# Weight panel loading in the projection phase: DMA granularity, its completion semaphore, and the landing counts of the splits that follow

A Trainium2 kernel in raw Bass, reviewed for correctness before it was run.

## The reference

~~~python
import math, functools
import jax, jax.numpy as jnp
from jax import lax
import numpy as np
D_MODEL = 1024
BATCH = 1
SEQ = 512
DEPTH = 1
DEC_BATCH = 8
DEC_SEQ = 4
PAST_LEN = 1024
PAGE_SIZE = 128
D_A = D_MODEL // 2
G_A = 4
C_G = D_A // G_A
CHUNK = 128
HEAD_DIM = 64
H_G = 8
GROUPS = ((128, 1), (512, 4), (2048, 16))
N_GROUPS = 3
N_HEADS_B = H_G * N_GROUPS
D_QKV = N_HEADS_B * HEAD_DIM
D_B_OUT = H_G * HEAD_DIM
N_KEYS = 129
SUB_BLOCK = 128
ROT_DIM = HEAD_DIM // 4
ROPE_THETA = 500000.0
D_FF = 4 * D_MODEL
D_PLE = 256
D_IN = 2 * D_A + 3 * D_QKV + 2 * D_MODEL
EPS = 1e-6
NEG = -1e30
kernel_name = "gated_gmlp_dilated_attn_decoder_step"
def _rmsnorm(x, g):
    xf = x.astype(jnp.float32)
    y = xf * lax.rsqrt(jnp.mean(xf * xf, axis=-1, keepdims=True) + EPS) * g.astype(jnp.float32)
    return y.astype(x.dtype)
def _rotary(x, pos):
    half = ROT_DIM // 2
    inv = ROPE_THETA ** (-jnp.arange(half, dtype=jnp.float32) * 2.0 / ROT_DIM)
    ang = pos.astype(jnp.float32)[:, None] * inv[None, :]
    cos = jnp.cos(ang)[:, None, :]
    sin = jnp.sin(ang)[:, None, :]
    x1 = x[..., :half].astype(jnp.float32)
    x2 = x[..., half:ROT_DIM].astype(jnp.float32)
    rot = jnp.concatenate([x1 * cos - x2 * sin, x2 * cos + x1 * sin], axis=-1).astype(x.dtype)
    return jnp.concatenate([rot, x[..., ROT_DIM:]], axis=-1)
def _chunk_mix_prompt(u, v, w_s, b_s):
    B, S, _ = u.shape
    ws = jnp.tril(w_s.astype(jnp.float32))
    vc = v.astype(jnp.float32).reshape(B, S // CHUNK, CHUNK, G_A, C_G)
    mix = jnp.einsum('gts,bcsgd->bctgd', ws, vc) + b_s.astype(jnp.float32).T[None, None, :, :, None]
    return (u.astype(jnp.float32) * mix.reshape(B, S, D_A)).astype(u.dtype)
def _chunk_mix_sample(u, v, w_s, b_s):
    B, T, _ = u.shape
    ws = jnp.tril(w_s.astype(jnp.float32))[:, :T, :T]
    vc = v.astype(jnp.float32).reshape(B, T, G_A, C_G)
    mix = jnp.einsum('gts,bsgd->btgd', ws, vc) + b_s.astype(jnp.float32)[:, :T].T[None, :, :, None]
    return (u.astype(jnp.float32) * mix.reshape(B, T, D_A)).astype(u.dtype)
def _dilated_group_prompt(q, k, v, d):
    B, S, H, Dh = q.shape
    span = SUB_BLOCK * d
    L = -(-S // span) * span
    nb = L // span
    def to_blocks(t):
        t = jnp.pad(t.astype(jnp.float32), ((0, 0), (0, L - S), (0, 0), (0, 0)))
        t = t.reshape(B, L // d, d, H, Dh).transpose(0, 2, 1, 3, 4)
        return t.reshape(B, d, nb, SUB_BLOCK, H, Dh)
    def with_prev(t):
        prev = jnp.pad(t[:, :, :-1], ((0, 0), (0, 0), (1, 0), (0, 0), (0, 0), (0, 0)))
        return jnp.concatenate([prev, t], axis=3)
    qb = to_blocks(q)
    kk = with_prev(to_blocks(k))
    vv = with_prev(to_blocks(v))
    s = jnp.einsum('brnqhd,brnkhd->brnhqk', qb, kk) / math.sqrt(Dh)
    i = jnp.arange(SUB_BLOCK)[:, None]
    j = jnp.arange(2 * SUB_BLOCK)[None, :]
    rel = SUB_BLOCK + i - j
    band = (rel >= 0) & (rel <= N_KEYS - 1)
    exists = (jnp.arange(nb)[:, None, None] > 0) | (j >= SUB_BLOCK)[None]
    mask = (band[None] & exists)[None, None, :, None]
    s = jnp.where(mask, s, NEG)
    m = jnp.max(s, axis=-1, keepdims=True)
    e = jnp.exp(s - m)
    den = jnp.sum(e, axis=-1, keepdims=True)
    o = jnp.einsum('brnhqk,brnkhd->brnhqd', e, vv) / den
    lse = (m + jnp.log(den))[..., 0]
    o = o.transpose(0, 1, 2, 4, 3, 5).reshape(B, d, L // d, H, Dh)
    o = o.transpose(0, 2, 1, 3, 4).reshape(B, L, H, Dh)[:, :S]
    lse = lse.transpose(0, 1, 2, 4, 3).reshape(B, d, L // d, H)
    lse = lse.transpose(0, 2, 1, 3).reshape(B, L, H)[:, :S]
    return o, lse
def _dilated_group_sample(q, k, v, kv_buf, d):
    T = q.shape[1]
    Wb = kv_buf.shape[2]
    kk = jnp.concatenate([kv_buf[:, 0], k.astype(kv_buf.dtype)], axis=1)
    vv = jnp.concatenate([kv_buf[:, 1], v.astype(kv_buf.dtype)], axis=1)
    idx = Wb + jnp.arange(T)[:, None] - jnp.arange(N_KEYS)[None, :] * d
    valid = idx >= 0
    idx = jnp.maximum(idx, 0)
    kg = kk[:, idx].astype(jnp.float32)
    vg = vv[:, idx].astype(jnp.float32)
    s = jnp.einsum('bthd,btjhd->bhtj', q.astype(jnp.float32), kg) / math.sqrt(q.shape[-1])
    s = jnp.where(valid[None, None], s, NEG)
    m = jnp.max(s, axis=-1, keepdims=True)
    e = jnp.exp(s - m)
    den = jnp.sum(e, axis=-1, keepdims=True)
    o = jnp.einsum('bhtj,btjhd->bhtd', e, vg) / den
    lse = (m + jnp.log(den))[..., 0]
    new_buf = jnp.stack([kk[:, -Wb:], vv[:, -Wb:]], axis=1)
    return o.transpose(0, 2, 1, 3), lse.transpose(0, 2, 1), new_buf
def _combine(outs, lses, dtype):
    w = jax.nn.softmax(jnp.stack(lses, axis=0), axis=0)[..., None]
    o = jnp.sum(w * jnp.stack(outs, axis=0), axis=0)
    return o.reshape(*o.shape[:-2], D_B_OUT).astype(dtype)
def _dilated_prompt(q, k, v):
    S = q.shape[1]
    outs, lses, states = [], [], []
    for gi, (win, dil) in enumerate(GROUPS):
        sl = slice(gi * H_G, (gi + 1) * H_G)
        o, lse = _dilated_group_prompt(q[:, :, sl], k[:, :, sl], v[:, :, sl], dil)
        outs.append(o)
        lses.append(lse)
        wb = min(win, S)
        states.append(jnp.stack([k[:, S - wb:, sl], v[:, S - wb:, sl]], axis=1))
    return _combine(outs, lses, q.dtype), states
def _dilated_sample(q, k, v, bufs):
    outs, lses, states = [], [], []
    for gi, (win, dil) in enumerate(GROUPS):
        sl = slice(gi * H_G, (gi + 1) * H_G)
        o, lse, nb = _dilated_group_sample(q[:, :, sl], k[:, :, sl], v[:, :, sl], bufs[gi], dil)
        outs.append(o)
        lses.append(lse)
        states.append(nb)
    return _combine(outs, lses, q.dtype), states
def _layer(x, pe, pos, g_mix, w_in, g_v, w_s, b_s, g_q, g_k, w_oa, w_ob, w_o,
           g_ffn, w_ff1, w_ff2, g_ple, w_ple_gate, w_ple_proj, mix_a, mix_b):
    lead = x.shape[:-1]
    h = _rmsnorm(x, g_mix)
    z = h @ w_in
    cuts = [D_A, 2 * D_A, 2 * D_A + D_QKV, 2 * D_A + 2 * D_QKV, 2 * D_A + 3 * D_QKV,
            2 * D_A + 3 * D_QKV + D_MODEL]
    u, va, q, k, v, gate_a, gate_b = jnp.split(z, cuts, axis=-1)
    u = jax.nn.gelu(u)
    va = _rmsnorm(jax.nn.gelu(va), g_v)
    a = mix_a(u, va, w_s, b_s)
    q = _rotary(_rmsnorm(q.reshape(*lead, N_HEADS_B, HEAD_DIM), g_q), pos)
    k = _rotary(_rmsnorm(k.reshape(*lead, N_HEADS_B, HEAD_DIM), g_k), pos)
    v = v.reshape(*lead, N_HEADS_B, HEAD_DIM)
    b, kv_states = mix_b(q, k, v)
    merged = jax.nn.sigmoid(gate_a) * (a @ w_oa) + jax.nn.sigmoid(gate_b) * (b @ w_ob)
    x = x + merged @ w_o
    h2 = _rmsnorm(x, g_ffn)
    x = x + jnp.square(jax.nn.relu(h2 @ w_ff1)) @ w_ff2
    gate = jax.nn.sigmoid(_rmsnorm(x, g_ple) @ w_ple_gate)
    x = x + gate * (pe @ w_ple_proj)
    return x, kv_states, va
def setup_inputs(seed: int = 0) -> dict:
    key = jax.random.key(seed)
    ks = jax.random.split(key, 32)
    f32 = jnp.float32
    def nrm(k, shape, scale=1.0):
        return jax.random.normal(k, shape, f32) * scale
    def gain(k, shape):
        return 1.0 + 0.05 * jax.random.normal(k, shape, f32)
    out = {
        "x_prompt": nrm(ks[0], (BATCH, SEQ, D_MODEL)),
        "x_sample": nrm(ks[1], (DEC_BATCH, DEC_SEQ, D_MODEL)),
        "p_prompt": nrm(ks[2], (DEPTH, BATCH, SEQ, D_PLE)),
        "p_sample": nrm(ks[3], (DEPTH, DEC_BATCH, DEC_SEQ, D_PLE)),
        "cache_kv_w128": nrm(ks[4], (DEPTH, DEC_BATCH, 2, min(GROUPS[0][0], PAST_LEN), H_G, HEAD_DIM)),
        "cache_kv_w512": nrm(ks[5], (DEPTH, DEC_BATCH, 2, min(GROUPS[1][0], PAST_LEN), H_G, HEAD_DIM)),
        "cache_kv_w2048": nrm(ks[6], (DEPTH, DEC_BATCH, 2, min(GROUPS[2][0], PAST_LEN), H_G, HEAD_DIM)),
        "g_mix": gain(ks[7], (DEPTH, D_MODEL)),
        "w_in": nrm(ks[8], (DEPTH, D_MODEL, D_IN), D_MODEL ** -0.5),
        "g_v": gain(ks[9], (DEPTH, D_A)),
        "w_s": nrm(ks[10], (DEPTH, G_A, CHUNK, CHUNK), CHUNK ** -0.5),
        "b_s": 1.0 + 0.1 * nrm(ks[11], (DEPTH, G_A, CHUNK)),
        "g_q": gain(ks[12], (DEPTH, HEAD_DIM)),
        "g_k": gain(ks[13], (DEPTH, HEAD_DIM)),
        "w_oa": nrm(ks[14], (DEPTH, D_A, D_MODEL), D_A ** -0.5),
        "w_ob": nrm(ks[15], (DEPTH, D_B_OUT, D_MODEL), D_B_OUT ** -0.5),
        "w_o": nrm(ks[16], (DEPTH, D_MODEL, D_MODEL), D_MODEL ** -0.5),
        "g_ffn": gain(ks[17], (DEPTH, D_MODEL)),
        "w_ff1": nrm(ks[18], (DEPTH, D_MODEL, D_FF), D_MODEL ** -0.5),
        "w_ff2": nrm(ks[19], (DEPTH, D_FF, D_MODEL), D_FF ** -0.5),
        "g_ple": gain(ks[20], (DEPTH, D_MODEL)),
        "w_ple_gate": nrm(ks[21], (DEPTH, D_MODEL, D_MODEL), D_MODEL ** -0.5),
        "w_ple_proj": nrm(ks[22], (DEPTH, D_PLE, D_MODEL), D_PLE ** -0.5),
    }
    return out
def reference(x_prompt, x_sample, p_prompt, p_sample, cache_kv_w128, cache_kv_w512, cache_kv_w2048,
              g_mix, w_in, g_v, w_s, b_s, g_q, g_k, w_oa, w_ob, w_o,
              g_ffn, w_ff1, w_ff2, g_ple, w_ple_gate, w_ple_proj):
    S = x_prompt.shape[1]
    T = x_sample.shape[1]
    pos_p = jnp.arange(S, dtype=jnp.int32)
    pos_s = PAST_LEN + jnp.arange(T, dtype=jnp.int32)
    xp, xs = x_prompt, x_sample
    kvp = ([], [], [])
    kvs = ([], [], [])
    cvp, cvs = [], []
    for l in range(DEPTH):
        lw = (g_mix[l], w_in[l], g_v[l], w_s[l], b_s[l], g_q[l], g_k[l], w_oa[l], w_ob[l], w_o[l],
              g_ffn[l], w_ff1[l], w_ff2[l], g_ple[l], w_ple_gate[l], w_ple_proj[l])
        xp, st_p, va_p = _layer(xp, p_prompt[l], pos_p, *lw,
                                mix_a=_chunk_mix_prompt, mix_b=_dilated_prompt)
        bufs = (cache_kv_w128[l], cache_kv_w512[l], cache_kv_w2048[l])
        xs, st_s, va_s = _layer(xs, p_sample[l], pos_s, *lw,
                                mix_a=_chunk_mix_sample,
                                mix_b=functools.partial(_dilated_sample, bufs=bufs))
        for gi in range(N_GROUPS):
            kvp[gi].append(st_p[gi])
            kvs[gi].append(st_s[gi])
        cvp.append(va_p[:, S - CHUNK:])
        cvs.append(va_s)
    kv128_prompt = jnp.stack(kvp[0], axis=0)
    kv512_prompt = jnp.stack(kvp[1], axis=0)
    kv2048_prompt = jnp.stack(kvp[2], axis=0)
    kv128_sample = jnp.stack(kvs[0], axis=0)
    kv512_sample = jnp.stack(kvs[1], axis=0)
    kv2048_sample = jnp.stack(kvs[2], axis=0)
    chunk_v_prompt = jnp.stack(cvp, axis=0)
    chunk_v_sample = jnp.stack(cvs, axis=0)
    return (xp, xs, kv128_prompt, kv512_prompt, kv2048_prompt,
            kv128_sample, kv512_sample, kv2048_sample, chunk_v_prompt, chunk_v_sample)
_drawn_inputs = setup_inputs
def setup_inputs(seed=0):
    import zlib
    import numpy as np
    out = dict(_drawn_inputs(seed))
    spreads = {}
    factors = {'g_q': 8.0, 'g_ple': 23.658}
    for name, (base, spread) in spreads.items():
        noise = np.random.default_rng([zlib.crc32(name.encode()), seed]).standard_normal(out[name].shape)
        drawn = base * np.exp(spread * noise) if base else spread * noise
        out[name] = __import__('jax').numpy.asarray(drawn.astype(out[name].dtype))
    for name, factor in factors.items():
        out[name] = (out[name] * factor).astype(out[name].dtype)
    return out
~~~

## The kernel before

This version passed the check below.

Parts that the change does not touch are left out, as marked.

~~~python
import numpy as np
import concourse.bass as bass
from concourse import mybir
from contextlib import ExitStack
F32, F32R, BF16 = mybir.dt.float32, mybir.dt.float32r, mybir.dt.bfloat16
ALU, ACT, AX = mybir.AluOpType, mybir.ActivationFunctionType, mybir.AxisListType
D, SEQ, NB, T = 1024, 512, 8, 4
NS = NB * T
NT = SEQ + NS
HALF = NT // 2
H, HD, NG = 8, 64, 3
WIN = (128, 512, 1024)
QKV = H * NG * HD
DA, DPLE, DFF = 512, 256, 4096
KD = D // 128
HP = 2 * KD + 1
EPS, SCALE = 1e-6, HD ** -0.5
GELU_A, GELU_B = 0.044715, 0.7978845608028654
PANELS = []
for _g in range(NG):
    for _kind in ("q", "k", "v"):
        PANELS += [(_kind, _g, 0), (_kind, _g, 1)]
PANELS += [("va", 0, 0), ("va", 0, 1), ("u", 0, 0), ("u", 0, 1)]
PANELS += [("ga", 0, 0), ("ga", 0, 1), ("oa", 0, 0), ("ga", 0, 2), ("ga", 0, 3), ("oa", 0, 1)]
PANELS += [("gb", 0, i) for i in range(4)] + [("ob", 0, 0), ("ob", 0, 1)]
PANELS += [("wo", 0, i) for i in range(4)] + [("pj", 0, 0)]
P_FF = len(PANELS)
NATURAL = ("k", "q", "v", "va")
COLS = {"oa": 512, "ob": 512, "pj": 1024}
UNITS = []
for _p, (_kind, _g, _i) in enumerate(PANELS):
    _n = 3 if _kind in NATURAL else COLS.get(_kind, 256) // 128
    UNITS += [(_p, _kind, _g, _i, _s) for _s in range(_n)]
U_FF = len(UNITS)
NFF = 4
FF_PANELS, FF_UNITS = 8, 16
P_PG, U_PG = P_FF + NFF * FF_PANELS, U_FF + NFF * FF_UNITS
STAGED = [k not in ("v", "ga", "gb", "pj") for (_, k, _, _, _) in UNITS]
UNIT = {}
for _u, (_p, _kind, _g, _i, _s) in enumerate(UNITS):
    UNIT[_kind, _i * (COLS.get(_kind, 256) // 128) + _s if _kind not in NATURAL else (_g, _i, _s)] = _u
SQ_KINDS = ("k", "q", "va", "u")
def summed_by_act(u):
# ... lines 44 to 52 left out
GELU = [u for u in range(U_FF) if UNITS[u][1] in ("va", "u")]
# ... lines 54 to 66 left out
SEVENS = [p for p in range(P_FF, P_PG) if seven(p)]
ALL_PANELS = range(P_PG + 4)
SPLITS, PAIRS = [], []
for _p in ALL_PANELS:
    SPLITS.append(SPLITS[-1] + (4 if seven(_p - 1) else 2) if _p else 0)
    PAIRS.append(PAIRS[-1] + (3 if seven(_p - 1) else 2) if _p else 0)
PRODUCTS = ("p1", "p2", "p5", "p6", "p4", "p3", "p7")
READY, PANEL_START, PAIR_FREE = {}, {}, {}
for _p in ALL_PANELS:
    PANEL_START[_p] = len(READY)
    if seven(_p):
        for _x in PRODUCTS:
            READY[_p, _x] = len(READY) + 1
        for _n, _x in enumerate(("p4", "p3", "p7")):
            PAIR_FREE[PAIRS[_p] + _n] = READY[_p, _x]
    else:
        _us = [_u for _u in range(U_FF) if UNITS[_u][0] == _p] if _p < P_FF else [U_FF + 2 * (_p - P_FF), U_FF + 2 * (_p - P_FF) + 1]
        for _u in _us:
            READY[_u] = len(READY) + 1
        PAIR_FREE[PAIRS[_p]] = PAIR_FREE[PAIRS[_p] + 1] = len(READY)
def raw_set(p):
    j, q = divmod(p - P_FF, FF_PANELS)
    if p < ff_panel(0, 3) or p >= P_PG or j == NFF - 1 and q > 5:
        return 0
    if p == ff_panel(0, 3):
        return 2
    return (p - ff_panel(0, 2)) % 2
def raw_before(p):
    return max((x for x in range(p) if raw_set(x) == raw_set(p)), default=None)
def raw_loads(p):
    return sum(raw_set(x) == raw_set(p) for x in range(p + 1))
def bank_pair(u):
    uu = (u - U_FF) % FF_UNITS
    p = P_FF + (u - U_FF) // 2
    if u >= U_PG or p < ff_panel(0, 2):
        return u % 2
    if seven(p):
        return (2 if (p - P_FF) % 2 == 0 else 0) + u % 2
    return (uu - 8 + 2) % 4
def pair_before(u):
    return max(x for x in range(U_FF - 2, u) if (bank_pair(x) if x >= U_FF else x % 2) == bank_pair(u)) if bank_pair(u) < 2 or any(
        bank_pair(x) == bank_pair(u) for x in range(U_FF, u)) else None
def late_split(s):
    _, kind, _, _, sub = UNITS[s]
    return sub == 0 and (kind in NATURAL or kind == "oa")
def stores_heads(u):
    _, kind, g, _, sub = UNITS[u]
    return sub == 2 or (kind == "k" and not (g == 0 and sub == 0))
PIECES = [(0, 2 * c + x, b) for c in range(H // 2) for b in range(2) for x in range(2)] + [(1, h, 0) for h in range(H)] + [(2, h, 0) for h in range(H)]
PIECE_SLOT = [18 + j for j in range(16)] + [36 + j for j in range(8)] + [54 + j for j in range(8)]
S_AT = {s: j for j, s in enumerate(PIECE_SLOT)}
def paired(j):
    return j < 30
def score_bank(j):
    return j % 2 if paired(j) else 0
NEXT_IN_BANK = {j: next((x for x in range(j + 1, len(PIECES)) if score_bank(x) == score_bank(j)), None) for j in range(len(PIECES))}
MASKED_BY_ACT = [x for x in NEXT_IN_BANK.values() if x is not None]
KEYS = (32, 32, 16)
CHUNKS = []
for _g in range(NG):
    for _kind in ("keys", "values"):
        CHUNKS += [(_kind, _g, _j, 2) for _j in range(0, KEYS[_g], 2)] + [(_kind, _g, KEYS[_g], 1)]
NCH = len(CHUNKS)
RING = 5
CHUNKS_IN_SLOT = ("000000000101202202102102102102213122102102102102112111"
                  "112022121010030112010100120313200000000000")
CHUNKS_AT = {_s: int(_n) for _s, _n in enumerate(CHUNKS_IN_SLOT)}
CH_SLOT = [_s for _s in sorted(CHUNKS_AT) for _ in range(CHUNKS_AT[_s])]
assert len(CH_SLOT) == NCH, (len(CH_SLOT), NCH)
CH_AT = {}
for _n, _s in enumerate(CH_SLOT):
    CH_AT.setdefault(_s, []).append(_n)
CH_FIRST = {(k, g): [c[:2] for c in CHUNKS].index((k, g)) for k in ("keys", "values") for g in range(NG)}
CH_LAST = {(k, g): max(n for n, c in enumerate(CHUNKS) if c[:2] == (k, g)) for k in ("keys", "values") for g in range(NG)}
KEYS_END = [CH_SLOT[CH_LAST["keys", g]] for g in range(NG)]
VALUES_END = CH_SLOT[CH_LAST["values", NG - 1]]
def kind_count(n):
    return sum(1 for c in CHUNKS[:n + 1] if c[0] == CHUNKS[n][0])
SLOTS = U_FF
COPY_AT = [s for s in range(0, 96, 3) if s not in (48, 51, 54, 57)] + [97, 99, 100, 102]
V_BACK = {35: (1, 0), 39: (1, 1), 53: (2, 0), 57: (2, 1)}
X_STEPS = {7: (2,), 11: (3,), 14: (4,)}
TJOBS = {}
TINDEX = {}
# ... lines 151 to 186 left out
SJOBS = {}
SINDEX = {}
# ... lines 189 to 201 left out
def small_steps(s):
    t, sc = TJOBS.get(s, []), [x for x in SJOBS.get(s, []) if not (paired(x[1]) and x[1] % 2)]
    steps = [("transposes", x) for x in t if x[0] == "qk"] + [("scores", x) for x in sc if x[0] == "piece"]
    steps += [("transposes", x) for x in t if x[0] != "qk"] + [("scores", x) for x in sc if x[0] != "piece"]
# ... lines 206 to 208 left out
STEPS = {s: small_steps(s) for s in range(SLOTS)}
def build(nc, t):
    ctx = ExitStack()
    with ctx:
        base = (nc.sbuf_base + 31) // 32 * 32
        A_H = 0
        A_W = A_H + 2 * KD * NT * 4
        A_C = A_W + 2 * 4096 + 4 * 8192
        A_QK = A_C + 4 * NT * 4
        A_QK1 = A_QK + KD * NT * 4
        A_V = A_QK1 + KD * NT * 4
        A_O = A_V + KD * NT * 4
        OB = 4 * H * 66 * 4
        A_F = A_O + 3 * OB
        A_X = A_O + KD * NT * 4
        A_R = A_F + 4096 + 8192
        A_S = A_R + RING * 4096
# ... lines 226 to 231 left out
        h_lo = sb("h_lo", [128, KD, NT], F32R, A_H + KD * NT * 4)
        w_raw = sb("w_raw", [128, 2, 1024], F32, A_W)
        w_hi = sb("w_hi", [128, 2, 2048], F32R, A_W + 8192)
        w_lo = sb("w_lo", [128, 2, 2048], F32R, A_W + 8192 + 16384)
# ... lines 236 to 246 left out
        V = [sb(f"V{g}", [128, 4, H, HD + 1], F32, A_V + 4 * NT * 4 * g) for g in range(2)]
# ... lines 248 to 267 left out
        PT = sb("PT", [128, 2, 512], F32, A_F + 8192)
# ... lines 269 to 286 left out
        A_K = at
# ... lines 288 to 290 left out
        A_T, XB = A_X + KD * NT * 4, 4 * HALF * 4
# ... lines 292 to 299 left out
        ones = sb("ones", [128, 128], F32, A_K + 2304)
        cs = sb("cs", [128, 5, 2, 16], F32, A_K + 2816)
        gq_b = sb("gq_b", [128, HD], F32, A_K + 3456)
        gk_b = sb("gk_b", [128, HD], F32, A_K + 3712)
        gcol = sb("gcol", [128, 3, KD], F32, A_K + 3968)
        mhalf = sb("mhalf", [128, 32], F32, A_K + 4064)
        st = sb("st", [128, 2, 32], F32, A_K + 4192)
        al = sb("al", [128, NG, 32], F32, A_K + 4448)
        mx = sb("mx", [128, 32], F32, A_K + 4832)
        rot = sb("rot", [128, 8, 16], F32, A_K + 4960)
        rot2 = sb("rot2", [128, 8, 16], F32, A_K + 5472)
        tril = sb("tril", [128, 128], F32, A_K + 5984)
        same_b = sb("same_b", [128, NS], F32, A_K + 6496)[NG * NS:128]
        kmask = sb("kmask", [128, 8], F32, A_K + 6624)
        fold = sb("fold", [128, 160], F32, A_K + 6656)
        mm = sb("mm", [8, NS], F32, A_K + 7296)
        fs = sb("fs", [128, 256], F32, A_K - 1024)[NS:2 * NS]
        mt, mx8 = Sn[0:H, 0:128], Sn[0:H, 128:256]
        assert A_T + 6 * XB + 8192 <= A_K + 1792
        assert base + ends[0] <= nc.sbuf_usable_end, (base + ends[0], nc.sbuf_usable_end)
        def pb(name, shape):
            return ctx.enter_context(nc.psum_tensor(name, shape, F32))
        gm = pb("gm", [128, 4, 512])
        psT = pb("psT", [128, 2, 512])
        psSO = pb("psSO", [128, 2, 512])
        psS, psO = psSO[:, 0], psSO[:, 1]
        def sem(name):
            return ctx.enter_context(nc.semaphore(name))
        w_landed = [[sem(f"w_landed{x}{hh}") for hh in range(2)] for x in range(3)]
        w_hi_done, w_lo_done = sem("w_hi_done"), sem("w_lo_done")
        unit_ready, unit_out, z_used = sem("unit_ready"), sem("unit_out"), sem("z_used")
        gain_scaled = sem("gain_scaled")
        act_sums = sem("act_sums")
        sq_ready, ssq_ready, rstd_ready = sem("sq_ready"), sem("ssq_ready"), sem("rstd_ready")
        lo_rows = sem("lo_rows")
        fin_ready = sem("fin_ready")
        fin_stored = [sem("fin_stored0"), sem("fin_stored1"), sem("heads_stored")]
        gelu_arg, gelu_tanh = sem("gelu_arg"), sem("gelu_tanh")
        v_stored = [[sem(f"v_stored{g}_{i}") for i in range(2)] for g in range(NG)]
        vn_stored, v_residues = [sem(f"vn_stored{g}") for g in range(NG)], [sem(f"v_residues{i}") for i in range(2)]
        t_ready, t_out, s_ready, max_ready = sem("t_ready"), sem("t_out"), sem("s_ready"), sem("max_ready")
        mask_written = sem("mask_written")
        exp_done, pv_ready, o_out = sem("exp_done"), sem("pv_ready"), sem("o_out")
        o_moved = sem("o_moved")
        chunk_landed = [sem(f"chunk_landed{r}") for r in range(RING)]
        late_landed = [sem(f"late_landed{r}") for r in range(RING)]
        q_landed, keys_used, values_used = sem("q_landed"), sem("keys_used"), sem("values_used")
        cache_copied = sem("cache_copied")
        MERGED = {UNIT["ob", m]: m for m in range(KD)}
        smp_masked, smp_exp, smp_den = sem("smp_masked"), sem("smp_exp"), sem("smp_den")
        top_row, top_all, top_exp, den_all, acc_ready = sem("top_row"), sem("top_all"), sem("top_exp"), sem("den_all"), sem("acc_ready")
        va_sq, va_rstd, va_done, va_stored = sem("va_sq"), sem("va_rstd"), sem("va_done"), sem("va_stored")
        mix_done, ab_hi, ab_lo = sem("mix_done"), sem("ab_hi"), sem("ab_lo")
        al_arg, al_exp, b_ready = sem("al_arg"), sem("al_exp"), sem("b_ready")
        ws_in, ws_done, ws_rows = sem("ws_in"), sem("ws_done"), sem("ws_rows")
        ident_in, gx_in, x_tile_in = sem("ident_in"), sem("gx_in"), [sem(f"x_tile_in{a}") for a in range(5)]
        const_in, const2_in, x_sq, x_rstd, x_scaled = sem("const_in"), sem("const2_in"), sem("x_sq"), sem("x_rstd"), sem("x_scaled")
        xt_ready = sem("xt_ready")
        h_hi_done, h_lo_done = sem("h_hi_done"), sem("h_lo_done")
        x2_in, p_in = sem("x2_in"), sem("p_in")
        x_gained, xc_summed, xc_hi_done, xc_lo_done = sem("x_gained"), sem("xc_summed"), sem("xc_hi_done"), sem("xc_lo_done")
        w_summed, part_out = sem("w_summed"), sem("part_out")
        half_ready, half_z, half_x = sem("half_ready"), sem("half_z"), sem("half_x")
        xsq, ss_done, hid_hi, hid_lo = sem("xsq"), sem("ss_done"), sem("hid_hi"), sem("hid_lo")
        n_sum, n_ms, n_pow, n_diag, gate_tanh = (sem("n_sum"), sem("n_ms"), sem("n_pow"), sem("n_diag"), sem("gate_tanh"))
        zeroed, y_nat, y_stored = sem("zeroed"), sem("y_nat"), sem("y_stored")
        dve_step, pool_step, act_step = sem("dve_step"), sem("pool_step"), sem("act_step")
        def wview(p, hh, j=None):
            if j is not None:
                if p < 4:
                    w, r0, c0 = t["w_ff1"], 0, j * 1024 + p * 256
                    v = w.rearrange("(k p) n -> p k n", p=128)
                else:
                    v = t["w_ff2"].rearrange("(k p) n -> p k n", p=128)
                    r0, c0 = j * 8, (p - 4) * 256
                return v[:, r0 + 4 * hh:r0 + 4 * hh + 4, c0:c0 + 256]
            if p >= P_PG:
                kind, g, i = "pg", 0, p - P_PG
            else:
                kind, g, i = PANELS[p]
            name, c0 = {"k": ("w_in", 2 * DA + QKV + g * 512 + i * 256), "q": ("w_in", 2 * DA + g * 512 + i * 256),
                        "v": ("w_in", 2 * DA + 2 * QKV + g * 512 + i * 256), "va": ("w_in", DA + i * 256), "u": ("w_in", i * 256),
                        "ga": ("w_in", 2 * DA + 3 * QKV + i * 256), "gb": ("w_in", 2 * DA + 3 * QKV + D + i * 256),
                        "oa": ("w_oa", i * 512), "ob": ("w_ob", i * 512), "wo": ("w_o", i * 256),
                        "pj": ("w_ple_proj", 0), "pg": ("w_ple_gate", i * 256)}[kind]
            n = COLS.get(kind, 256)
            nk = 1024 // n
            return t[name].rearrange("(k p) n -> p k n", p=128)[:, hh * nk:(hh + 1) * nk, c0:c0 + n]
        CONSTS, CONSTS2 = 16 * 9, 16 * 4
        def bc(ap, axis, n):
            v = ap.unsqueeze(axis)
            shape = list(v.shape)
            shape[axis] = n
            return v.broadcast_to(shape)
        def chunk_loads(n):
            kind, g, j, nk = CHUNKS[n]
            x, r = (0 if kind == "keys" else 1), n % RING
            out = []
            if nk == 1:
                v = t[f"kvs{g}"][:, x, WIN[g] - T:WIN[g]]
                return [(kv[tt:128:T, r, 0], v) for tt in range(T)]
            v = t[f"cache{g}"][:, x]
            if g == 1:
                v = v.rearrange("b (j p) f -> b j p f", p=16)
                return [(kv[:, r, y], v[:, j + y]) for y in range(2)]
            v = v.rearrange("b (c j) f -> b c j f", c=4)
            for tt in range(T):
                if g == 0:
                    out.append((kv[tt:128:T, r], v[:, :, j:j + 2]))
                else:
                    out += [(kv[tt:128:T, r, y], v[:, :, 16 * (j + y) + tt]) for y in range(2)]
            return out
        def chunk_count(n):
            return sum(16 * len(chunk_loads(x)) for x in range(n % RING, n + 1, RING) if (CHUNKS[x][1] == 2) == (CHUNKS[n][1] == 2))
        def landed(n):
            return (late_landed if CHUNKS[n][1] == 2 else chunk_landed)[n % RING]
        q_rows = nc.dram_tensor("q_rows", [NG, NS, 512], F32, kind="Internal").ap()
        V_STORES = [16, 16 * 4, 16 * 4]
# ... lines 418 to 420 left out
        FIN_STORES = [0, 0, 0]
# ... lines 422 to 427 left out
            for i in range(2):
                n = kqn(UNIT[kind, (g, i, 2)])
                engine.wait_ge(fin_stored[n % 3], fin_count(n))
        def s_bank(j):
            return gm[:, 3] if score_bank(j) else psS[:]
        def mask_of(j):
            g, _, pair = PIECES[j]
            return bc(masks[:, 2 + g], 1, 4) if g else bc(masks[:, 2:4], 1, 2) if pair else masks[:, 0:4]
        def x_bank(a, half):
            if a in (0, 3):
                return psT[:, half]
            if a == 1:
                return (psS, psO)[half][:]
            return gm[:, 2 + half]
        def raw(p, hh):
            return (w_raw[:, hh].rearrange("p (k n) -> p k n", k=4), w_more[hh], x_gain[hh][:, :, 0:256])[raw_set(p)]
        def w_pair(hi, n):
            return hi[:, n % 4 // 2, n % 2 * 1024:n % 2 * 1024 + 1024]
        def block_of(flat, m):
            return flat.rearrange("p (k n) -> p k n", k=4)[:, :, 128 * m:128 * m + 128]
        def banks(u):
            return (gm[:, 0:2], gm[:, 2:4], psT, psSO)[bank_pair(u)]
        block = ctx.enter_context(nc.Block())
        @block.sync
        def _(sp):
            def load_panel(p):
                q = raw_before(p)
                j = (p - P_FF) // FF_PANELS if P_FF <= p < P_PG else None
                for hh in range(2):
                    if q is not None:
                        sp.wait_ge(w_lo_done, SPLITS[q] + (4 - hh if seven(q) else hh + 1))
                    if raw_set(p) == 1 and raw_loads(p) == 1:
                        sp.wait_ge(unit_ready, PANEL_START[ff_panel(0, 2)])
                    if raw_set(p) == 2:
                        sp.wait_ge(xc_summed, 4)
                    nk = 1024 // (256 if p >= P_FF else COLS.get(PANELS[p][0], 256))
                    dst = raw(p, hh) if p >= P_FF else w_raw[:, hh].rearrange("p (k n) -> p k n", k=nk)
                    sp.dma_start(dst, wview((p - P_FF) % FF_PANELS if j is not None else p, hh, j)).then_inc(w_landed[raw_set(p)][hh], 16)
            def load_chunk(n):
                kind, g, j, nk = CHUNKS[n]
                if n >= RING:
                    sp.wait_ge(keys_used if CHUNKS[n - RING][0] == "keys" else values_used, kind_count(n - RING))
                if nk == 1 and kind == "keys":
                    wait_heads(sp, "k", g)
                if nk == 1 and kind == "values":
                    sp.wait_ge(vn_stored[g], 16 * 2)
                for dst, src in chunk_loads(n):
                    sp.dma_start(dst, src).then_inc(chunk_landed[n % RING], 16)
            def load_queries(g):
                wait_heads(sp, "q", g)
                if g:
                    sp.wait_ge(keys_used, kind_count(CH_LAST["keys", g - 1]))
                src = q_rows[g].rearrange("(b t) f -> b t f", t=T)
                for tt in range(T):
                    sp.dma_start(Qb[tt:128:T], bc(src[:, tt], 1, 4)).then_inc(q_landed, 16)
            for a in range(2):
                sp.dma_start(xn[:, a], t["x_prompt"][128 * a:128 * a + 128]).then_inc(x_tile_in[a], 16)
# ... lines 485 to 492 left out
            for s in range(SLOTS):
                p, kind, g, i, sub = UNITS[s]
                if sub == 0 and p + 1 < len(PANELS) and s != 54:
                    load_panel(p + 1)
                if s == 52:
# ... lines 498 to 538 left out
                    sp.dma_start(pns[:], t["p_sample"]).then_inc(p_in, 16)
            for p in range(P_FF, P_PG + 4):
                load_panel(p)
            for m0, m1 in ((0, 4), (4, 7), (7, 8)):
                cols = slice(128 * m0, 128 * m1)
                sp.wait_ge(y_nat, m1)
                sp.dma_start(t["y_sample"][:, cols], xs[:, cols]).then_inc(y_stored, 16)
                if m1 < KD:
                    sp.wait_ge(t_out, TINDEX[("y", m1 - 1)] + 1)
                    sp.dma_start(t["y_prompt"].rearrange("(b p) d -> p b d", p=128)[:, :, cols], xn[:, :, cols]).then_inc(y_stored, 16)
            sp.wait_ge(cache_copied, 16 * (64 + 32 + 16))
            for x in range(3):
                sp.wait_ge(fin_stored[x], FIN_STORES[x])
            for g in range(NG):
                wait_values(sp, g)
            for g in range(NG):
                sp.wait_ge(vn_stored[g], 16 * 2)
            sp.wait_ge(va_stored, 16 * 2)
            sp.wait_ge(y_stored, 16 * 6)
        @block.scalar
        def _(act):
            steps = [0]
            def link(ins):
                steps[0] += 1
                ins.then_inc(act_step, 1)
                act.wait_ge(act_step, steps[0])
            def split_hi(pp, r, free):
                for hh in range(2):
                    act.wait_ge(w_landed[0][hh], (pp + 1) * 16)
                    if hh == 0 and free is not None:
                        act.wait_ge(unit_ready, free)
                    nc.scalar.copy(w_hi[:, r, hh * 1024:(hh + 1) * 1024], w_raw[:, hh]).then_inc(w_hi_done, 1)
            def half_hi(pp, hh):
                act.wait_ge(w_landed[0][hh], (pp + 1) * 16)
                act.wait_ge(unit_ready, panel_end(pp - 2))
                nc.scalar.copy(w_hi[:, pp % 2, hh * 1024:(hh + 1) * 1024], w_raw[:, hh]).then_inc(w_hi_done, 1)
            def pair_hi(p, hh, n):
                act.wait_ge(unit_ready, PAIR_FREE[PAIRS[p] + n - 4])
                nc.scalar.copy(w_pair(w_hi, PAIRS[p] + n).rearrange("p (k n) -> p k n", k=4), raw(p, hh)).then_inc(w_hi_done, 1)
            def raw_hi(p, hh):
                act.wait_ge(w_landed[raw_set(p)][hh], raw_loads(p) * 16)
                pair_hi(p, hh, 0 if seven(p) else hh)
            def one_hi(p):
                n = SEVENS.index(p)
                act.wait_ge(w_landed[raw_set(p)][0], raw_loads(p) * 16)
                if n >= 2:
                    act.wait_ge(unit_ready, READY[SEVENS[n - 2], "p1"])
                nc.scalar.copy(w_one_hi[:, n % 2].rearrange("p (k n) -> p k n", k=4), raw(p, 0)[:, :, 0:128]).then_inc(w_hi_done, 1)
            def sums_hi(p, hh, n):
                act.wait_ge(w_summed, 4 * SEVENS.index(p) + 4)
                pair_hi(p, hh, n)
            def part(p, n):
                bank, dst = ((1, sq[:, 0, 0:HALF]), (0, sq[:, 1, HALF:NT]), (1, sq[:, 0, HALF:NT]), (1, sq[:, 1, 0:HALF]))[n]
                act.wait_ge(unit_ready, READY[p, ("p1", "p5", "p6", "p7")[n]])
                x = SEVENS.index(p)
                if x:
                    act.wait_ge(unit_out, U_FF + 2 * (SEVENS[x - 1] - P_FF) + 1 + n % 2)
                else:
                    act.wait_ge(ss_done, KD)
                u = U_FF + 2 * (p - P_FF)
                src = banks(u + 1)[:, 1, 0:HALF] if bank else banks(u)[:, 1, 0:HALF]
                nc.scalar.copy(dst, src).then_inc(part_out, 1)
            def squares_hi(p, m):
                j, uu = divmod(2 * (p - P_FF) + m, FF_UNITS)
                act.wait_ge(z_used, j * FF_UNITS + zc(U_FF) + uu)
                nc.scalar.copy(x2_hi[:, uu], z[:, m]).then_inc(hid_hi, 1)
            def stage_slot(u):
                n = zc(u)
                if n > 2:
                    act.wait_ge(z_used, n - 2)
                    prev = [x for x in range(u) if zc(x) == n - 2 and STAGED[x]][0]
                    if UNITS[prev][1] in ("k", "q") and not summed_by_act(prev):
                        act.wait_ge(ssq_ready, sums_of_dve(prev))
# ... lines 612 to 717 left out
            def gained_hi(n, m, zu):
                act.wait_ge(z_used, zu)
                if n == 1 and m == 0:
                    act.wait_ge(w_lo_done, SPLITS[ff_panel(NFF - 1, 5)] + 2)
                nc.scalar.activation(h_hi[:, m], xT[:, m], ACT.Copy, scale=gcol[:, n + 1, m:m + 1]).then_inc(h_hi_done, 1)
            def take_transposes(job):
# ... lines 724 to 750 left out
                elif kind == "pt":
                    j = job[1]
                    c0 = 128 if PIECES[j][0] == 0 and PIECES[j][2] == 0 else 0
                    if j >= 2:
                        act.wait_ge(pv_ready, j - 1)
                    nc.scalar.copy(PT[:, j % 2, c0:512], src[:, c0:512]).then_inc(t_out, 1)
                elif kind == "ws":
                    nc.scalar.copy(wsT[:], src.rearrange("p (g n) -> p g n", g=4)).then_inc(t_out, 1)
# ... lines 759 to 798 left out
            def take_output(j):
                g, hd, pair = PIECES[j]
                O = (O_blk, O1, O2)[g]
# ... lines 802 to 805 left out
                W = HD + 1
# ... lines 807 to 846 left out
            for s in range(SLOTS):
# ... lines 848 to 867 left out
                if kind == "pj":
                    if sub == 0:
                        act.wait_ge(unit_ready, READY[UNIT["wo", 7]])
                    gained_hi(0, sub, zc(UNIT["wo", sub]))
                for job in TJOBS.get(s, []):
                    take_transposes(job)
                if s - 1 in KEYS_END:
# ... lines 875 to 882 left out
                for job in SJOBS.get(s, []):
                    j = job[1]
                    g_, hd, pair = PIECES[j]
                    O = (O_blk, O1, O2)[g_]
# ... lines 887 to 1031 left out
        def _(pe):
# ... lines 1033 to 1056 left out
            def panel_split(p, n, k):
                if k * n % 1024 == 0:
                    pe.wait_ge(w_hi_done, 2 * p + k * n // 1024 + 1)
                    pe.wait_ge(w_lo_done, 2 * p + k * n // 1024 + 1)
            def natural_unit(u):
                p, kind, g, i, sub = UNITS[u]
# ... lines 1063 to 1089 left out
                return last
            def block_unit(r, n, c0, nk, pair, rh, rl, k0=0, wait_k=None, u=0, split=None):
                for k in range(nk):
                    if split is not None:
                        panel_split(split, n, k)
                    if wait_k is not None:
                        pe.wait_ge(*wait_k(k))
                    wh = w_hi[:, r, k * n + c0:k * n + c0 + 128]
                    wl = w_lo[:, r, k * n + c0:k * n + c0 + 128]
                    for w, x, first, end in ((wh, rh, k == 0, False), (wh, rl, False, False), (wl, rh, False, k == nk - 1)):
                        for half in range(2):
                            last = nc.tensor.matmul(pair[:, half, 0:HALF], w, x[:, k0 + k, half * HALF:(half + 1) * HALF],
                                                    start=first, stop=end)
                    if k < nk - 1:
                        between(u, k, nk)
                last.then_inc(unit_ready, 1)
                return last
# ... lines 1107 to 1113 left out
            def unit(u):
# ... lines 1115 to 1117 left out
                else:
                    b2 = gm[:, 2 * (u % 2):2 * (u % 2) + 2]
                    pe.wait_ge(unit_out, u if UNITS[u - 1][1] in NATURAL and (u - 1) % 3 // 2 == u % 2 else u - 1)
                    n = COLS.get(kind, 256)
                    r = p % 2
                    split = p if sub == 0 else None
# ... lines 1124 to 1258 left out
            def values(j):
# ... lines 1260 to 1267 left out
                W = HD + 1
# ... lines 1269 to 1318 left out
            def weights_in(p):
                pe.wait_ge(w_hi_done, SPLITS[p] + 2)
                pe.wait_ge(w_lo_done, SPLITS[p] + 2)
                return PAIRS[p] // 2 % 2
            def pair_free(u):
# ... lines 1324 to 1331 left out
            def seven_products(p):
# ... lines 1333 to 1338 left out
                t1, t2, t3, t4 = [[xc_hi[x], xc_lo[x]] for x in range(4)]
                pe.wait_ge(w_lo_done, SPLITS[p] + 1)
                pair_free(u + 1)
                product(p, "p1", B, one, x11, True)
                pe.wait_ge(w_lo_done, SPLITS[p] + 2)
                pair_free(u)
                product(p, "p2", A, bd[0], x21, True)
                pe.wait_ge(w_lo_done, SPLITS[p] + 3)
                if n == 0:
                    pe.wait_ge(xc_lo_done, 4)
                product(p, "p5", C, yu[1], t1, True)
                pe.wait_ge(w_lo_done, SPLITS[p] + 4)
                pe.wait_ge(part_out, 4 * n + 1)
                product(p, "p6", B, wv[0], t2, False)
# ... lines 1353 to 1357 left out
            def early_and_late(p, early):
                j, u = (p - P_FF) // FF_PANELS, U_FF + 2 * (p - P_FF)
                r = PAIRS[p] // 2 % 2
                for k0, k1 in ((0, early), (early, KD)):
                    for sub in range(2):
                        if k0 == 0:
                            pair_free(u + sub)
                        for k in range(k0, k1):
                            if sub == 0:
                                if k % 4 == 0:
                                    pe.wait_ge(w_lo_done, SPLITS[p] + k // 4 + 1)
                                pe.wait_ge(hid_lo, j * KD + (k + 1))
                            wh, wl = [x[:, r, k * 256 + 128 * sub:k * 256 + 128 * sub + 128] for x in (w_hi, w_lo)]
# ... lines 1371 to 1411 left out
        def _(dve):
            steps = [0]
            vec = nc.vector
            def link(ins):
                steps[0] += 1
                ins.then_inc(dve_step, 1)
                dve.wait_ge(dve_step, steps[0])
            def split_lo(pp, r):
                for hh in range(2):
                    dve.wait_ge(w_hi_done, pp * 2 + (hh + 1))
                    cols = slice(hh * 1024, hh * 1024 + 1024)
                    vec.tensor_tensor(w_lo[:, r, cols], w_raw[:, hh], w_hi[:, r, cols].bitcast(F32),
                                      ALU.subtract).then_inc(w_lo_done, 1)
            def half_lo(pp, hh):
                cols = slice(hh * 1024, hh * 1024 + 1024)
                dve.wait_ge(w_hi_done, pp * 2 + (hh + 1))
                vec.tensor_tensor(w_lo[:, pp % 2, cols], w_raw[:, hh], w_hi[:, pp % 2, cols].bitcast(F32),
                                  ALU.subtract).then_inc(w_lo_done, 1)
            def pair_lo(p, hh, n):
                x = PAIRS[p] + n
                dve.wait_ge(w_hi_done, SPLITS[p] + ((2, 3, 4)[n] if seven(p) else n + 1))
                vec.tensor_tensor(w_pair(w_lo, x).rearrange("p (k n) -> p k n", k=4), raw(p, hh),
                                  w_pair(w_hi, x).rearrange("p (k n) -> p k n", k=4).bitcast(F32), ALU.subtract).then_inc(w_lo_done, 1)
            def one_lo(p):
                n = SEVENS.index(p)
                dve.wait_ge(w_hi_done, SPLITS[p] + 1)
                vec.tensor_tensor(w_one_lo[:, n % 2].rearrange("p (k n) -> p k n", k=4), raw(p, 0)[:, :, 0:128],
                                  w_one_hi[:, n % 2].rearrange("p (k n) -> p k n", k=4).bitcast(F32), ALU.subtract).then_inc(w_lo_done, 1)
            def add_blocks(p, n):
                top, low = [[raw(p, hh)[:, :, 128 * m:128 * m + 128] for m in range(2)] for hh in range(2)]
                out, other = ((low[1], top[1]), (top[1], top[0]), (top[0], low[1]), (low[0], top[0]))[n]
                if n == 0:
                    dve.wait_ge(w_lo_done, SPLITS[p] + 2)
                else:
                    dve.wait_ge(w_summed, 4 * SEVENS.index(p) + n)
# ... lines 1447 to 1493 left out
            def rotate_heads(u):
# ... lines 1495 to 1518 left out
                vec.tensor_tensor(a, fv[:, :, :, 0:16], cos, ALU.mult)
                halves = "p t h (x d) -> p t h x d"
                link(vec.tensor_tensor(b.rearrange(halves, x=2), fv[:, :, :, 0:16].rearrange(halves, x=2)[:, :, :, ::-1],
                                       sn.rearrange(halves, x=2), ALU.mult))
                link(vec.tensor_tensor(fv[:, :, :, 0:16], a, b, ALU.add))
            def scale_heads(u):
# ... lines 1525 to 1564 left out
            def take_scores(job):
# ... lines 1566 to 1568 left out
                O = (O_blk, O1, O2)[g]
# ... lines 1570 to 1579 left out
            def take_keys(n):
                _, g, j, nk = CHUNKS[n]
                c = kv[:, n % RING, 0:nk]
                dve.wait_ge(landed(n), chunk_count(n))
                dve.wait_ge(q_landed, 16 * T * (g + 1))
                link(vec.tensor_tensor(c, c, bc(Qb[:], 1, nk), ALU.mult))
                vec.tensor_reduce(sc[:, j:j + nk], heads(c), AX.X, ALU.add).then_inc(keys_used, 1)
            def mask_weights(g):
                n = KEYS[g] + 1
# ... lines 1589 to 1614 left out
            def take_values(n):
                _, g, j, nk = CHUNKS[n]
                c = kv[:, n % RING, 0:nk]
                first = n == CH_FIRST["values", 0]
                dve.wait_ge(landed(n), chunk_count(n))
                out = vec.tensor_tensor(heads(acc[:] if first else c), heads(c), bc(sc[:, j:j + nk], 3, HD), ALU.mult)
                if first:
                    out.then_inc(values_used, 1)
                else:
                    link(out)
                    dve.wait_ge(values_used, kind_count(n) - 1)
                    vec.tensor_tensor(acc[:, 0:nk], acc[:, 0:nk], c, ALU.add).then_inc(values_used, 1)
            def flat(O):
                return O[:].rearrange("p a h d -> p (a h) d")
# ... lines 1629 to 1688 left out
            for s in range(SLOTS):
# ... lines 1690 to 1732 left out
                if s == 72:
                    dve.wait_ge(al_exp, 1)
                    dve.wait_ge(o_moved, 256)
                    W = HD + 1
# ... lines 1737 to 1819 left out
                if kind == "pj":
# ... lines 1821 to 1824 left out
                    gained_lo(0, sub)
                for job in SJOBS.get(s, []):
                    take_scores(job)
                if tail:
                    scale_heads(s - 1)
                for g_ in range(NG):
                    if s == KEYS_END[g_] + 1:
                        sum_weights(g_)
                first = CH_AT.get(s, [])[:1] if kind in ("k", "q") and sub < 2 else []
                for n in first:
                    (take_keys if CHUNKS[n][0] == "keys" else take_values)(n)
                if late_split(s):
                    split_lo(p + 1, (p + 1) % 2)
                if kind in ("k", "q") and sub < 2:
                    scale_heads(s)
                for n in CH_AT.get(s, [])[len(first):]:
                    (take_keys if CHUNKS[n][0] == "keys" else take_values)(n)
                if s in KEYS_END:
# ... lines 1843 to 1954 left out
        def _(pool):
# ... lines 1956 to 1980 left out
            def load_chunk(n):
                kind, g, j, nk = CHUNKS[n]
                pool.wait_ge(keys_used if CHUNKS[n - RING][0] == "keys" else values_used, kind_count(n - RING))
                if nk == 1 and kind == "keys":
                    wait_heads(pool, "k", g)
                if nk == 1 and kind == "values":
                    pool.wait_ge(vn_stored[g], 16 * 2)
                for dst, src in chunk_loads(n):
# ... lines 1989 to 2108 left out
_OUTS = [("y_prompt", (1, SEQ, D)), ("y_sample", (NB, T, D))] + \
# ... lines 2110 to 2112 left out
def kernel(**inputs):
# ... lines 2114 to 2117 left out
    for name, value in list(inputs.items()) + list(constants().items()):
        a = np.ascontiguousarray(value)
        arrays[f"in_{name}"] = a
        ap[name] = nc.dram_tensor(f"in_{name}", a.shape, mybir.dt.from_np(a.dtype), kind="ExternalInput").ap()
    for name, shape in _OUTS:
        ap[name] = nc.dram_tensor(f"out_{name}", shape, F32, kind="ExternalOutput").ap()
# ... lines 2124 to 2148 left out
~~~

## The change

Each 128 x 2048 fp32 weight panel used to arrive as two half-panel DMAs with one semaphore per half. The change fetches every projection panel after the first with one DMA covering both halves of `w_raw`, counted on a new semaphore `w_whole`, so fewer and larger transfers are issued. Panel 0 keeps its halves so that the first split can start early, and the feed-forward and gate panels keep theirs. The waits on `w_landed[0]` are rebased with `landed_loads`, since the middle panels no longer count there.

~~~diff
--- before.py
+++ after.py
@@ -94,8 +94,10 @@
 def raw_before(p):
     return max((x for x in range(p) if raw_set(x) == raw_set(p)), default=None)
 def raw_loads(p):
     return sum(raw_set(x) == raw_set(p) for x in range(p + 1))
+def landed_loads(p):
+    return raw_loads(p) - (P_FF - 1 if raw_set(p) == 0 else 0)
 def bank_pair(u):
     uu = (u - U_FF) % FF_UNITS
     p = P_FF + (u - U_FF) // 2
     if u >= U_PG or p < ff_panel(0, 2):
@@ -324,8 +326,9 @@
         psSO = pb("psSO", [128, 2, 512])
         psS, psO = psSO[:, 0], psSO[:, 1]
         def sem(name):
             return ctx.enter_context(nc.semaphore(name))
+        w_whole = sem("w_whole")
         w_landed = [[sem(f"w_landed{x}{hh}") for hh in range(2)] for x in range(3)]
         w_hi_done, w_lo_done = sem("w_hi_done"), sem("w_lo_done")
         unit_ready, unit_out, z_used = sem("unit_ready"), sem("unit_out"), sem("z_used")
         gain_scaled = sem("gain_scaled")
@@ -363,9 +366,9 @@
         xsq, ss_done, hid_hi, hid_lo = sem("xsq"), sem("ss_done"), sem("hid_hi"), sem("hid_lo")
         n_sum, n_ms, n_pow, n_diag, gate_tanh = (sem("n_sum"), sem("n_ms"), sem("n_pow"), sem("n_diag"), sem("gate_tanh"))
         zeroed, y_nat, y_stored = sem("zeroed"), sem("y_nat"), sem("y_stored")
         dve_step, pool_step, act_step = sem("dve_step"), sem("pool_step"), sem("act_step")
-        def wview(p, hh, j=None):
+        def wview(p, hh, j=None, halves=1):
             if j is not None:
                 if p < 4:
                     w, r0, c0 = t["w_ff1"], 0, j * 1024 + p * 256
                     v = w.rearrange("(k p) n -> p k n", p=128)
@@ -383,9 +386,9 @@
                         "oa": ("w_oa", i * 512), "ob": ("w_ob", i * 512), "wo": ("w_o", i * 256),
                         "pj": ("w_ple_proj", 0), "pg": ("w_ple_gate", i * 256)}[kind]
             n = COLS.get(kind, 256)
             nk = 1024 // n
-            return t[name].rearrange("(k p) n -> p k n", p=128)[:, hh * nk:(hh + 1) * nk, c0:c0 + n]
+            return t[name].rearrange("(k p) n -> p k n", p=128)[:, hh * nk:(hh + halves) * nk, c0:c0 + n]
         CONSTS, CONSTS2 = 16 * 9, 16 * 4
         def bc(ap, axis, n):
             v = ap.unsqueeze(axis)
             shape = list(v.shape)
@@ -452,8 +455,14 @@
         def _(sp):
             def load_panel(p):
                 q = raw_before(p)
                 j = (p - P_FF) // FF_PANELS if P_FF <= p < P_PG else None
+                if 0 < p < P_FF:
+                    sp.wait_ge(w_lo_done, 2 * p)
+                    nk = 2048 // COLS.get(PANELS[p][0], 256)
+                    dst = w_raw.rearrange("p h n -> p (h n)").rearrange("p (k n) -> p k n", k=nk)
+                    sp.dma_start(dst, wview(p, 0, None, 2)).then_inc(w_whole, 16)
+                    return
                 for hh in range(2):
                     if q is not None:
                         sp.wait_ge(w_lo_done, SPLITS[q] + (4 - hh if seven(q) else hh + 1))
                     if raw_set(p) == 1 and raw_loads(p) == 1:
@@ -563,25 +572,28 @@
                 ins.then_inc(act_step, 1)
                 act.wait_ge(act_step, steps[0])
             def split_hi(pp, r, free):
                 for hh in range(2):
-                    act.wait_ge(w_landed[0][hh], (pp + 1) * 16)
+                    if pp:
+                        act.wait_ge(w_whole, pp * 16)
+                    else:
+                        act.wait_ge(w_landed[0][hh], 16)
                     if hh == 0 and free is not None:
                         act.wait_ge(unit_ready, free)
                     nc.scalar.copy(w_hi[:, r, hh * 1024:(hh + 1) * 1024], w_raw[:, hh]).then_inc(w_hi_done, 1)
             def half_hi(pp, hh):
-                act.wait_ge(w_landed[0][hh], (pp + 1) * 16)
+                act.wait_ge(w_landed[0][hh], 2 * 16)
                 act.wait_ge(unit_ready, panel_end(pp - 2))
                 nc.scalar.copy(w_hi[:, pp % 2, hh * 1024:(hh + 1) * 1024], w_raw[:, hh]).then_inc(w_hi_done, 1)
             def pair_hi(p, hh, n):
                 act.wait_ge(unit_ready, PAIR_FREE[PAIRS[p] + n - 4])
                 nc.scalar.copy(w_pair(w_hi, PAIRS[p] + n).rearrange("p (k n) -> p k n", k=4), raw(p, hh)).then_inc(w_hi_done, 1)
             def raw_hi(p, hh):
-                act.wait_ge(w_landed[raw_set(p)][hh], raw_loads(p) * 16)
+                act.wait_ge(w_landed[raw_set(p)][hh], landed_loads(p) * 16)
                 pair_hi(p, hh, 0 if seven(p) else hh)
             def one_hi(p):
                 n = SEVENS.index(p)
-                act.wait_ge(w_landed[raw_set(p)][0], raw_loads(p) * 16)
+                act.wait_ge(w_landed[raw_set(p)][0], landed_loads(p) * 16)
                 if n >= 2:
                     act.wait_ge(unit_ready, READY[SEVENS[n - 2], "p1"])
                 nc.scalar.copy(w_one_hi[:, n % 2].rearrange("p (k n) -> p k n", k=4), raw(p, 0)[:, :, 0:128]).then_inc(w_hi_done, 1)
             def sums_hi(p, hh, n):
~~~

## The check

The check is the build for the chip, then a run in the instruction-level simulator with its race detector on. The run must end, and the outputs must be finite and agree with the reference within bounds. The ways it can end:

A. it passes
B. a data race: two accesses to the same memory (SBUF, PSUM or DRAM) that nothing orders, a PSUM bank conflict among them
C. a semaphore race: a wait that different increments can meet, or an increment or clear that is not ordered with a wait and can change what the wait sees
D. deadlock or hang: instructions wait on each other for ever, whether the build finds the cycle, the simulator stops, or the run times out
E. NaN or inf turns up in an output or on the way
F. wrong values: finite, but they differ from the reference by more than the check allows
G. a read of memory that was never written or still holds another tile's data, or an access out of bounds
H. the build refuses the kernel: no space, an operand or instruction that the hardware rules do not allow, or a check of the builder such as low-precision accumulation
I. the chip stops the program with an error

## The review, before the run

**Reuse of `w_raw` (highest risk).** The whole-panel DMA overwrites both halves. ACT reads them in `split_hi`. DVE reads them in `split_lo`, after `w_hi_done`.
- The new guard is `sp.wait_ge(w_lo_done, 2 * p)`. Panels up to `P_FF` split in two steps each, so 2p means both halves of panel p-1 have been subtracted by DVE.
- Each of those subtractions waited for the ACT copy of the same half, so both readers are finished.
- The old code used the same bound for its second half (`SPLITS[q] + hh + 1` = 2(p-1)+2). Only the first half now starts later.

**Counts on `w_whole`.** `PANELS` has 18+4+6+6+5 = 39 entries, so `P_FF` = 39.
- Panels 1 to 38 each add 16, and panel p brings the total to 16p. `split_hi` waits for `pp * 16`, which matches.
- Load p+1 waits for `w_lo_done` 2(p+1). That follows both ACT copies of panel p, and hence both waits on `w_whole`. Two loads are never in flight on this semaphore, so no partial count from a later DMA can satisfy an earlier wait.

**Counts on `w_landed[0]`.** Panel 0 gives 16 per half, and `split_hi` waits 16 when `pp` is 0.
- The next increment comes from panel 39, giving 32.
- `raw_loads(39)` is 40, and `landed_loads(39)` = 40 - 38 = 2, so the wait is 32.
- Later set-0 panels continue at 3, 4 and so on. Sets 1 and 2 subtract nothing and are unchanged.
- `raw_hi` and `one_hi` both use the rebased count.

**`half_hi`, the place that deserves the least trust.** It now waits for the constant `2 * 16`, although it still takes `pp`. That is right only for `pp` = 39.
- A call with an earlier panel would wait for 32 while only 16 has arrived, and would hang. A call with panel 40 would pass one load early and race the DMA.
- Likewise, `split_hi(39)` would wait for 624 on a semaphore that ends at 608.
- The call sites are not shown. The feed-forward phase has its own `raw_hi`/`pair_hi`. `half_hi` waits for `panel_end(pp - 2)` in each half separately, which suits panel 39 being split one half at a time. A constant of two loads fits only that use.

**Deadlock.** SP already blocked on 2p before finishing `load_panel(p)`, so its position relative to the chunk loads is the same. Inside `split_hi` and `split_lo` the two halves follow each other directly. Nothing needed for the second half of panel p-1 depends on the first half of panel p. PE's `panel_split` still counts `w_hi_done` and `w_lo_done`, two per panel.

**Layout and bounds.** In `wview`, `nk` is 1024//n per half, and `halves=2` takes k in 0:2nk.
- n=256 gives 8 blocks of the 1024-row weights.
- `oa`/`ob` (n=512) give 4 blocks of 512 rows.
- `pj` (n=1024) gives 2 blocks of 256 rows.
- The destination uses 2048//n, which is the same 8, 4 or 2. Flattening `"p h n -> p (h n)"` puts block hh*nk+k exactly where the two half loads put it. The splits therefore read the same values, and numerics are unchanged.

**Build.** `w_raw.rearrange(...)` is called without `[:]`, unlike most of the file; a tensor should allow it, but that is a small risk. The new semaphore makes about 120 named ones, under the 256 on the core (the Trainium skill's overview page), of which some are reserved. The DMA has 1024 runs over 16 engines, far from the descriptor limit on the skill's page "DMA: Bandwidth & Descriptors".

**Transition to panel 39.** `raw_before(39)` is 38, so its halves wait for `w_lo_done` 77 and 78. These are the two splits of the last whole-panel load, so the change of granularity is ordered.

**Uninitialised reads.** Every half that is read has been covered by panel 0's halves or by the whole DMA before the matching wait can pass.

Chances: A 83%, B 3%, C 1%, D 5%, E 0%, F 1%, G 1%, H 6%, I 0%.

Forecast: A.

## The result

The version passed the check. It also gave the right result on a Trainium2 chip.

## An earlier try

An earlier version of this change failed with a data race:

~~~text
RaceCondition: Single-core race (core 0)
READ(w_raw_51) without proper synchronization with prior op WRITE(w_raw_51) that updates w_landed00 to 16, but this READ only waited on w_landed00 >= 0. The prior op is SDMA packets on HWDGE queue of SP (qSPDynamicHW) engines 0,1,2,3,4,5,6,7,8,9,10,11,12,13,14,15 (#2 on engine 0).
Prior Instruction I-147 :  SP DMACopy out=[dt.float32@w_raw_51_set:[[2048, 128], [256, 4], [1, 256]]] in=[dt.float32@in_w_in_set+1024:[[7680, 128], [983040, 4], [1, 256]]] queue=qSPDynamicHW mode=Copy oob_is_err=True cce_op=AluOpType.bypass single_packet=False ant_dge_precooked=True  update:S[w_landed00]+=16
Current Instruction I-759 : ACT TensorCopy wait:S[w_whole]>=0 out=[dt.float32r@w_hi_52_set:[[4096, 128], [1, 1024]]] in=[dt.float32@w_raw_51_set:[[2048, 128], [1, 1024]]]  update:S[w_hi_done]++1
~~~

From that version to this one:

~~~diff
--- before.py
+++ after.py
@@ -567,19 +567,22 @@
         @block.scalar
         def _(act):
             steps = [0]
             def link(ins):
                 steps[0] += 1
                 ins.then_inc(act_step, 1)
                 act.wait_ge(act_step, steps[0])
             def split_hi(pp, r, free):
                 for hh in range(2):
-                    act.wait_ge(w_whole, pp * 16)
+                    if pp:
+                        act.wait_ge(w_whole, pp * 16)
+                    else:
+                        act.wait_ge(w_landed[0][hh], 16)
                     if hh == 0 and free is not None:
                         act.wait_ge(unit_ready, free)
                     nc.scalar.copy(w_hi[:, r, hh * 1024:(hh + 1) * 1024], w_raw[:, hh]).then_inc(w_hi_done, 1)
             def half_hi(pp, hh):
                 act.wait_ge(w_landed[0][hh], 2 * 16)
                 act.wait_ge(unit_ready, panel_end(pp - 2))
                 nc.scalar.copy(w_hi[:, pp % 2, hh * 1024:(hh + 1) * 1024], w_raw[:, hh]).then_inc(w_hi_done, 1)
             def pair_hi(p, hh, n):
                 act.wait_ge(unit_ready, PAIR_FREE[PAIRS[p] + n - 4])
~~~

## Which parts matter

Each of these was run through the same check:

- the change without its part at lines 456 to 567 (from `for hh in range(2):`) of the kernel before: failed with a data race ("RaceCondition: Single-core race (core 0) / READ(w_raw_51) without proper synchronization with prior op WRITE(w_raw_51) that updates w_landed00 to 640, but this READ only waited on w_landed00 >= 624. The prior op is SDMA packets on HWDGE queue of SP (qSPDynamicHW) engines 0,1,2,3,4,5,6,7,8,9,10,11,12,13,14,15 (#337 on engine 0). / Prior Instruction I-652 :  SP DMACopy wait:S[w_lo_done]>=77 out=[dt.float32@w_raw_51_set:[[2048, 128], [256, 4], [1, 256]]] in=[dt.float32@in_w_ff1_set:[[4096, 128], [524288, 4], [1, 256]]] queue=qSPDynamicHW mode=Copy oob_is_er")
- the change without its part at lines 572 to 572 (from `act.wait_ge(w_landed[0][hh], (pp + 1) * 16)`) of the kernel before: deadlocked ("DeadlockException: Deadlock detected! / simulate(): machine quiescent with 19 timeline(s) still parked — deadlock: /   core 0 I-13341: parked on SemWait { wait: SyncWait { sync_type: semaphore, id: 107, ant_name: Some("w_hi_done"), wait_mode: sem_ge_imm, wait_value: Some(79), wait_reg: None }, receive_overhead_ns: 7 }")
- the change without its part at lines 579 to 583 (from `act.wait_ge(w_landed[raw_set(p)][hh], raw_loads(p) * 16)`) of the kernel before: deadlocked ("DeadlockException: Deadlock detected! / simulate(): machine quiescent with 9 timeline(s) still parked — deadlock: /   core 0 I-13376: parked on SemWait { wait: SyncWait { sync_type: semaphore, id: 107, ant_name: Some("w_hi_done"), wait_mode: sem_ge_imm, wait_value: Some(81), wait_reg: None }, receive_overhead_ns: 7 }")

## Why

The change moves panels 1 to 38 off `w_landed[0]` and onto `w_whole`. Every wait on the old semaphore after panel 0's therefore needed a new number, and ACT's `split_hi` had to watch the semaphore its own load raises. The runs test most of these places.

**Panel 0 in `split_hi`.** Panel 0 still arrives as two halves on `w_landed`, so `if pp:` keeps `act.wait_ge(w_landed[0][hh], 16)` for it. The earlier try waited `pp * 16` on `w_whole` for every panel, which is 0 at panel 0. The tool shows just that: the write "updates w_landed00 to 16", and the reader has `wait:S[w_whole]>=0`. The source offset 1024 is `2 * DA`, the column of panel 0. A wait for zero orders nothing, so it was a data race.

**Panels 1 to 38 in `split_hi`.** Load p raises `w_whole` to 16p, and the split waits `pp * 16`. Before the DMA, `sp.wait_ge(w_lo_done, 2 * p)` requires both DVE subtractions of panel p-1. Each of those waited for the ACT copy of its half. Both readers of both halves are done, and two loads are never in flight on `w_whole`. A bound of `2 * p - 1`, enough for the old first half, would let the DMA overwrite half 1 while it is still being read (not run).

**Panel 39 in `half_hi`.** `P_FF` is 39, so in this version panel 39 is the second load counted on each `w_landed[0]` semaphore: 2 x 16 = 32.
- With the old wait, `(pp + 1) * 16` is 640 for panel 39. On ACT that wait precedes the copy that raises `w_hi_done` to 79. On DVE the wait for 79 precedes the subtraction that raises `w_lo_done`. On SP, `load_panel(40)` follows `load_panel(39)` and waits for `w_lo_done` 79. So ACT waits for SP, SP for DVE, and DVE for ACT. The run deadlocked with a wait parked on `w_hi_done` 79.
- With the whole-panel load and the new `split_hi` wait taken out, but the constant 32 kept, the load of panel 39 raises the semaphore to 640. That load is from `in_w_ff1` and waits `w_lo_done`>=77. The read was covered only to 624, which is the old `split_hi` wait for panel 38 (39 x 16). The wait for 32 had long been met, and the run failed with a data race.

Together these pin the constant to panel 39 and tie it to the new load path.

**Later panels in `raw_hi` and `one_hi`.** `landed_loads` subtracts `P_FF - 1` = 38 for set 0 only. For panel 40, `raw_loads` is 41, so the old wait is 656 where the new count is 48. ACT's wait in `raw_hi(40)` stands before its copy. DVE's subtraction stands after that copy, and SP's next set-0 load stands after the subtraction. The ring is the same one panel later, and the run with these lines restored deadlocked with `w_hi_done` 81 parked.

**Layout.** In the whole load, `nk` is 2048//n on the destination, and `wview(p, 0, None, 2)` takes twice the blocks. Block hh*(1024//n)+k lands where the half load put it, so the splits read the same numbers.

**Not settled.** The run that left out lines 579 to 583 restored `raw_hi` and `one_hi` together and stopped at panel 40, so it says nothing about `one_hi` by itself. No run loosened `2 * p`. Nothing shown says whether fewer DMAs saved time.

## On a chip

This version also gave the right result on a Trainium2 chip, so what remains open is timing variation beyond the runs reported. The Trainium skill's page "DMA: Bandwidth & Descriptors" warns that two DMAs in flight on one semaphore can satisfy a wait early; the code avoids that on `w_whole`, because each load waits for `w_lo_done` at `2 * p` first. No speed was shown.

## The review in hindsight

The forecast of A was right. The deciding step was counting `w_landed[0]` across the gap: 16 from panel 0, 32 from panel 39, and `landed_loads(39)` = 2. It also noted that "`split_hi` waits 16 when `pp` is 0", which is the very place the earlier try got wrong.

The review named `half_hi` as the place that deserves the least trust and argued from `panel_end(pp - 2)` and the separate halves that the constant fits only panel 39. The runs bear this out: restoring the old wait left a wait for `w_hi_done` 79 parked, the first split of panel 39, and keeping 32 with the old loads raced at 640 against 624.

Its largest remaining doubt by number was the build at 6%, where it named `w_raw.rearrange(...)` without `[:]` as a small risk; the build accepted it. No real flaw in the argument shows.

## What to carry to other kernels

When some loads move to a new completion semaphore, list every wait on the old one and recount it. Here a count left too high deadlocked, and a count too low for the loads in use raced. Check the first trip by itself: a wait whose value comes out as zero orders nothing, and so does not cover a load that stays on the old semaphore. When two loads are merged into one, the merged load must be ordered after the readers of both parts, here by the wait for `w_lo_done` at `2 * p`.
